# A change to a kernel

A Trainium2 kernel in Tile. Each change is traced through the code before it is run; then its result is given, and at the end why.

## The inputs

From the reference program:

~~~python
D_MODEL = 1024
BATCH = 1
SEQ = 1024
DEPTH = 1
DEC_BATCH = 1
DEC_SEQ = 32
PAST_LEN = 1024
CHUNK = 64
GLA_HEADS = 4
GLA_DK = 128
GLA_DV = 256
GLA_KEY = GLA_HEADS * GLA_DK
GLA_VAL = GLA_HEADS * GLA_DV
GLA_RANK = 16
GLA_TAU = 16.0
CONV_DIM = D_MODEL
CONV_W = 3
D_FF = -(-8 * D_MODEL // (3 * 256)) * 256
N_MOD = 6
EPS = 1e-6
IN_SIZES = (GLA_KEY, GLA_KEY, GLA_VAL, GLA_VAL, GLA_RANK, CONV_DIM, CONV_DIM, CONV_DIM, D_MODEL, D_MODEL)
IN_DIM = sum(IN_SIZES)
kernel_name = 'streaming_gla_shortconv_hybrid'
_drawn_inputs = setup_inputs
def setup_inputs(seed: int = 0) -> dict:
    key = jax.random.key(seed)
    ks = jax.random.split(key, 24)
    f32 = jnp.float32
    D = D_MODEL
    def nrm(k, shape, scale):
        return jax.random.normal(k, shape, f32) * scale
    return {
        'x_prompt': nrm(ks[0], (BATCH, SEQ, D), 1.0),
        'x_sample': nrm(ks[1], (DEC_BATCH, DEC_SEQ, D), 1.0),
        'c_prompt': nrm(ks[2], (BATCH, D), 1.0),
        'c_sample': nrm(ks[3], (DEC_BATCH, D), 1.0),
        'state_gla': nrm(ks[4], (DEPTH, DEC_BATCH, GLA_HEADS, GLA_DK, GLA_DV), 0.5),
        'cache_conv': nrm(ks[5], (DEPTH, DEC_BATCH, CONV_W - 1, CONV_DIM), 1.0),
        'w_mod': nrm(ks[6], (DEPTH, D, N_MOD * D), 0.5 * D ** -0.5),
        'b_mod': nrm(ks[7], (DEPTH, N_MOD * D), 0.02),
        'norm1_g': 1.0 + nrm(ks[8], (DEPTH, D), 0.02),
        'w_in': nrm(ks[9], (DEPTH, D, IN_DIM), D ** -0.5),
        'w_alpha': nrm(ks[10], (DEPTH, GLA_RANK, GLA_KEY), GLA_RANK ** -0.5),
        'b_alpha': nrm(ks[11], (DEPTH, GLA_KEY), 0.02),
        'gla_norm_g': 1.0 + nrm(ks[12], (DEPTH, GLA_DV), 0.02),
        'w_gla_out': nrm(ks[13], (DEPTH, GLA_VAL, D), GLA_VAL ** -0.5),
        'conv_w': nrm(ks[14], (DEPTH, CONV_W, CONV_DIM), CONV_W ** -0.5),
        'conv_b': nrm(ks[15], (DEPTH, CONV_DIM), 0.02),
        'w_conv_out': nrm(ks[16], (DEPTH, CONV_DIM, D), CONV_DIM ** -0.5),
        'w_o': nrm(ks[17], (DEPTH, D, D), D ** -0.5),
        'norm2_g': 1.0 + nrm(ks[18], (DEPTH, D), 0.02),
        'w_ffn_in': nrm(ks[19], (DEPTH, D, 2 * D_FF), D ** -0.5),
        'w_ffn_out': nrm(ks[20], (DEPTH, D_FF, D), D_FF ** -0.5),
        'norm_f_g': 1.0 + nrm(ks[21], (D,), 0.02),
    }
def setup_inputs(seed=0):
    import zlib
    import numpy as np
    out = dict(_drawn_inputs(seed))
    spreads = {}
    factors = {'b_alpha': 5.162, 'gla_norm_g': 8.0, 'conv_b': 8.0, 'norm2_g': 5.624, 'norm_f_g': 2.766}
    for name, (base, spread) in spreads.items():
        noise = np.random.default_rng([zlib.crc32(name.encode()), seed]).standard_normal(out[name].shape)
        drawn = base * np.exp(spread * noise) if base else spread * noise
        out[name] = __import__('jax').numpy.asarray(drawn.astype(out[name].dtype))
    for name, factor in factors.items():
        out[name] = (out[name] * factor).astype(out[name].dtype)
    return out
~~~

## The kernel

This version passes the check below. Parts that the changes do not touch are left out, as marked.

~~~python
from contextlib import ExitStack
import concourse.bass as bass
import concourse.tile as tile
from concourse import mybir
from concourse._compat import with_exitstack
F32 = mybir.dt.float32
F32R = mybir.dt.float32r
U8 = mybir.dt.uint8
AF = mybir.ActivationFunctionType
ALU = mybir.AluOpType
P = 128
D = 1024
KT = D // P
S = 1024
DS = 32
T = S + DS
NB = 3
BO = (0, 384, 768, T)
BW = 384
H = 4
DK = 128
DV = 256
RANK = 16
DFF = 2816
FT = DFF // P
EPS = 1e-6
QSCALE = DK ** -0.5
ITAU = 1.0 / 16.0
LEVELS = (64, 32, 16, 8, 4, 2, 1)
PARTS = (5, 5, 6, 6)
DVE_ADD = (5,)
KKB = 3
VSB = 1
EBB = 2
NRM = 5
DGL = 4
SSETS = 1
DTB = 1
ORDER2 = "p0 p1 p2 p3 p4 p5 p6 p7 s0 s1 w0 s2 s3 w1 s4 h0 h1 h2 s5 h3 s6 h4 s7 h5 h6 h7 c1".split()
W_LO = ('dve', 'pool')
W1_LO = ('pool', 'dve', 'pool', 'pool')
ORDER = "x0 w0 c0 m0 x1 c1 m1 x2 w1 x3 c2 m2 x4 w2 w3 g0 c4 c3 g1 x5 m3 m4 x6 x7 s0 s1 g2 g3 c5 m5 c7 c6 m6 g4 m7 g5 g6 g7".split()
Q0, K0, G0, CB0, CC0, CH0, GA0, GB0 = 0, 4, 8, 16, 24, 32, 40, 48
def blk(b):
    return slice(BO[b], BO[b + 1])
def wd(b):
    return BO[b + 1] - BO[b]
def segs(b):
    lo, hi = BO[b], BO[b + 1]
    if hi <= S:
        return [(lo, hi, 0)]
    return [(lo, S, 0), (S, hi, 1)]
# ... lines 53 to 81 left out
):
    nc = tc.nc
    const = ctx.enter_context(tc.tile_pool(name="const", bufs=1))
    wp = ctx.enter_context(tc.tile_pool(name="wp", bufs=2))
    r1 = ctx.enter_context(tc.tile_pool(name="r1", bufs=16))
    psm = ctx.enter_context(tc.tile_pool(name="psm", bufs=4, space=bass.MemoryType.PSUM))
    psx = ctx.enter_context(tc.tile_pool(name="psx", bufs=4, space=bass.MemoryType.PSUM))
    dram = ctx.enter_context(tc.tile_pool(name="dram", bufs=1, space=bass.MemoryType.DRAM))
    def f(t):
        return t.bitcast(F32)
    q_d = dram.tile([P, H, T], F32, name="q_d")
    k_d = dram.tile([P, H, T], F32, name="k_d")
    b_d = dram.tile([P, H, T], F32, name="b_d")
    v_d = dram.tile([T, H * DV], F32, name="v_d")
    o_d = dram.tile([P, 2 * H, T], F32, name="o_d")
    c_d = [dram.tile([P, T], F32, name=f"c_d{j}") for j in range(KT)]
    mg_d = [dram.tile([P, T], F32, name=f"mg_d{j}") for j in range(KT)]
    sb_d = [dram.tile([P, T], F32, name=f"sb_d{j}") for j in range(KT)]
    ident = const.tile([P, P], F32, name="ident")
    ones = const.tile([P, P], F32, name="ones")
    masks = const.tile([P, 2 * len(LEVELS) + 1, P], U8, name="masks")
    epst = const.tile([P, 1], F32, name="epst")
    bmod = const.tile([P, 48], F32, name="bmod")
    ngs = const.tile([P, 3, KT], F32, name="ngs")
    glag = const.tile([P, 2], F32, name="glag")
    convp = const.tile([P, 4, KT], F32, name="convp")
    balpha = const.tile([P, H], F32, name="balpha")
    mods = const.tile([P, 2, 48], F32, name="mods")
    cco = const.tile([P, 2, KT, 2], F32, name="cco")
    nc.vector.memset(ones, 1.0)
    nc.vector.memset(epst, EPS)
    def mm(ps, lhsT, rhs, start, stop):
        nc.tensor.matmul(ps, lhsT, rhs, start=start, stop=stop)
    def split(raw, hi, lo, hi_eng="act", lo_eng="pool"):
        if hi_eng == "act":
            nc.scalar.copy(hi, raw)
        else:
            nc.vector.tensor_copy(hi, raw)
        if lo_eng == "pool":
            nc.gpsimd.tensor_tensor(lo, raw, f(hi), op=ALU.subtract)
        else:
            nc.vector.tensor_tensor(lo, raw, f(hi), op=ALU.subtract)
    uid = [0]
    def nm(s):
        uid[0] += 1
        return f"{s}_{uid[0]}"
    pin = [False]
    def load(dst, src):
        ins = nc.sync.dma_start(dst, src)
        if pin[0]:
            tc.keep_in_program_order(ins)
    def load_w(ap, nk=KT, w=P, hi_eng="act", lo_eng="pool", raw=None, hl=None):
        if raw is None:
            raw = wp.tile([P, nk, w], F32, tag="raw", name=nm("raw"), bufs=2)
        if hl is None:
            hi = wp.tile([P, nk, w], F32R, tag="whi", name=nm("whi"), bufs=3)
            lo = wp.tile([P, nk, w], F32R, tag="wlo", name=nm("wlo"), bufs=3)
        else:
            hi, lo = hl
        load(raw, ap)
        split(raw, hi, lo, hi_eng, lo_eng)
        return hi, lo
    def gemm_block(ps, w, act, b, ks):
        hi, lo = w
        n = len(ks)
        for i, k in enumerate(ks):
            ah, al = act[k]
            mm(ps[:, : wd(b)], hi[:, k, :], ah[:, blk(b)], i == 0, False)
            mm(ps[:, : wd(b)], hi[:, k, :], al[:, blk(b)], False, False)
            mm(ps[:, : wd(b)], lo[:, k, :], ah[:, blk(b)], False, i == n - 1)
    def gemm(w, act, evac, nk=KT, blocks=range(NB)):
        for b in blocks:
            ps = psm.tile([P, 512], F32, tag="m", name=nm("ps"))
            gemm_block(ps, w, act, b, list(range(nk)))
            evac(b, ps[:, : wd(b)])
    with tc.tile_pool(name="p1", bufs=1) as p1:
        SL = "s"
        NSL = 9
        cb = p1.tile([P, 2, D], F32, name="cb")
        b1 = const.tile([P, KT], F32, name="b1")
        am1 = const.tile([P, 2, KT], F32, name="am1")
        am2 = const.tile([P, 2, KT], F32, name="am2")
# ... lines 164 to 166 left out
        warm = p1.tile([P, 1], F32, name="warm")
        nc.scalar.activation(warm, epst, AF.Sqrt)
        nc.vector.tensor_scalar(b1, bmod[:, 8:16], 1.0, None, op0=ALU.add)
        def cond(s):
            if s:
                load(cb[:, s, :], c_row[:, s * D : (s + 1) * D].to_broadcast([P, D]))
                return
            crow = p1.tile([1, D], F32, tag="wm", name=nm("crow"), bufs=5)
            load(crow, c_row[:, s * D : (s + 1) * D])
            for i in range(2):
                ps = psm.tile([P, 512], F32, tag="m", name=nm("pscb"))
                mm(ps, ones[0:1, :], crow[:, i * 512 : (i + 1) * 512], True, True)
                nc.vector.tensor_copy(cb[:, s, i * 512 : (i + 1) * 512], ps)
        pin[0] = True
        cond(0)
        def mod_tile(j, s=None):
            wm = p1.tile([P, D], F32, tag="wm", name=nm("wm"), bufs=5)
            load(wm, w_modT[j])
            for st in (0, 1) if s is None else (s,):
                junk = p1.tile([P, D], F32, tag="junk", name=nm("junk"), bufs=1)
                nc.vector.tensor_tensor_reduce(
                    junk, wm, cb[:, st, :], 1.0, 0.0, ALU.mult, ALU.add, mods[:, st, j : j + 1]
                )
        def scale_col(k, s):
            mod_tile(8 + k, s)
            nc.vector.tensor_scalar(
                am1[:, s, k : k + 1], mods[:, s, 8 + k : 9 + k], b1[:, k : k + 1], ngs[:, 0, k : k + 1],
                op0=ALU.add, op1=ALU.mult,
            )
        def shift_col(k, s):
            mod_tile(k, s)
            nc.vector.tensor_tensor(mods[:, s, k : k + 1], mods[:, s, k : k + 1], bmod[:, k : k + 1], op=ALU.add)
        HW = BO[2]
        xs, sqs, xm, ws = [], [], [], []
        ssq0 = p1.tile([P, T], F32, tag="sq", name="ssq0", bufs=4)
        def load_x(k):
            x = p1.tile([P, T], F32, tag=SL, name=f"x{k}", bufs=NSL)
            load(x, xT[k])
            xs.append(x)
            if k == 0:
                nc.scalar.activation(ssq0, x, AF.Square)
                sqs.append(ssq0)
                return
            sq = p1.tile([P, T], F32, tag="sq", name=nm("sq"), bufs=4)
            nc.scalar.activation(sq, x, AF.Square)
            (nc.vector if k in DVE_ADD else nc.gpsimd).tensor_tensor(ssq0, ssq0, sq, op=ALU.add)
        def scaled(k):
            hi, lo = (r1.tile([P, HW], F32R, tag="r1", name=nm("xm")) for _ in range(2))
            nc.scalar.activation(hi, xs[k][:, :HW], AF.Copy, scale=am1[:, 0, k : k + 1])
            nc.vector.scalar_tensor_tensor(
                lo, xs[k][:, :HW], am1[:, 0, k : k + 1], f(hi), op0=ALU.mult, op1=ALU.subtract
            )
            xm.append((hi, lo))
        def kmajor(pss, w3, act, k):
            ah, al = act
            for (i, b), t in pss.items():
                hi, lo = w3[i]
                ps = t[:, : wd(b)]
                mm(ps, hi[:, k, :], ah[:, blk(b)], k == 0, False)
                mm(ps, hi[:, k, :], al[:, blk(b)], False, False)
                mm(ps, lo[:, k, :], ah[:, blk(b)], False, k == KT - 1)
        def banks(keys):
            return {(i, b): ((psm, psx)[b]).tile([P, 512], F32, tag="mx"[b], name=nm("psk")) for i, b in keys}
        msc = p1.tile([P, 9], F32, name="msc")
        nc.gpsimd.memset(msc, 1.0)
        rstds = []
        def sums():
            psq = psx.tile([P, 512], F32, tag="x", name="psq")
            for c in range(9):
                n = min(P, T - c * P)
                for i, sq in enumerate(sqs):
                    mm(psq[:n, c : c + 1], sq[:, c * P : c * P + n], ones[:, 0:1], i == 0, i == len(sqs) - 1)
            nc.scalar.activation(msc[:, 0:8], psq[:, 0:8], AF.Sqrt, bias=epst, scale=1.0 / D)
            nc.scalar.activation(msc[:DS, 8:9], psq[:DS, 8:9], AF.Sqrt, bias=epst[:DS], scale=1.0 / D)
            nc.vector.reciprocal(msc, msc)
        def spread():
            rstd = p1.tile([P, T], F32, tag="sq", name="rstd", bufs=4)
            rstds.append(rstd)
            for c0, c1 in ((0, 4), (4, 8), (8, 9)):
                psb = psx.tile([P, 512], F32, tag="x", name=nm("psb"))
                n = min(P, T - c0 * P)
                for c in range(c0, c1):
                    mm(psb[:, (c - c0) * P : (c - c0) * P + n], msc[:, c : c + 1].to_broadcast([P, P]), ident[:, :n], True, True)
                w = (c1 - c0 - 1) * P + n
                nc.scalar.copy(rstd[:, c0 * P : c0 * P + w], psb[:, :w])
        pss = banks(((0, 0), (0, 1), (1, 0), (1, 1), (2, 0), (2, 1), (3, 0)))
        for item in ORDER:
# ... lines 254 to 260 left out
            elif kind == "w":
                hl = [p1.tile([P, KT, P], F32R, name=nm("hl")) for _ in range(2)] if k == 3 else None
# ... lines 263 to 269 left out
        xsm = p1.tile([P, KT, DS], F32, name="xsm")
        hs = p1.tile([P, KT, 2, DS], F32R, name="hs")
        def modulate_sample(k):
            xr, (hi, lo) = xsm[:, k, :], h[k]
            bias, scale = mods[:, 1, k : k + 1], am1[:, 1, k : k + 1]
            nc.scalar.activation(hi[:, S:T], xr, AF.Identity, bias=bias, scale=scale)
            nc.scalar.activation(xr, xr, AF.Identity, bias=bias, scale=scale)
            nc.vector.tensor_tensor(lo[:, S:T], xr, f(hi[:, S:T]), op=ALU.subtract)
            nc.gpsimd.tensor_copy(hs[:, k, 0, :], f(hi[:, S:T]))
            nc.gpsimd.tensor_copy(hs[:, k, 1, :], f(lo[:, S:T]))
        stk = []
        for i in range(4):
            tag, bufs = ("sq", 4) if i < 3 else (SL, NSL)
            stk.append(p1.tile([P, T], F32, tag=tag, name=nm("st"), bufs=bufs))
# ... lines 284 to 286 left out
        for item in ORDER2:
# ... lines 288 to 296 left out
            else:
                hi, lo = (r1.tile([P, T + 2], F32R, tag="r1", name=nm("h")) for _ in range(2))
# ... lines 299 to 311 left out
        def evac_to(dst_d, hd, scale):
            st = p1.tile([P, T], F32, tag=SL, name=nm("st"), bufs=NSL)
            def ev(b, ps):
                nc.scalar.activation(st[:, blk(b)], ps, AF.Copy, scale=scale)
                if b == NB - 1:
                    nc.scalar.dma_start(dst_d[:, hd, :], st)
            return ev
        pss = banks(((0, 1), (1, 0), (1, 1), (2, 0), (2, 1)))
# ... lines 320 to 328 left out
        war = p1.tile([P, KT, RANK], F32, tag="wm", name="war", bufs=5)
        wa = p1.tile([P, KT, 6, RANK], F32R, name="wa")
# ... lines 331 to 335 left out
        alr = p1.tile([6 * RANK, H * DK], F32, tag="wm", name="alr", bufs=5)
        al = p1.tile([6 * RANK, H * DK], F32R, name="al")
# ... lines 338 to 349 left out
        A = p1.tile([6 * RANK, T], F32R, tag="sq", name="A", bufs=4)
        for b in range(NB):
# ... lines 352 to 354 left out
            ps = psm.tile([P, 512], F32, tag="m", name=nm("psa"))
# ... lines 356 to 365 left out
        for m0, m1 in ((0, 8), (8, 15)):
            mf = p1.tile([P, 8, P], F32, tag="wm", name=nm("mf"), bufs=5)
            nc.scalar.dma_start(mf[:, : m1 - m0, :], masks_in[:, m0:m1, :])
            nc.vector.tensor_copy(masks[:, m0:m1, :], mf[:, : m1 - m0, :])
        cm = p1.tile([P, T], F32, tag=SL, name="cm", bufs=NSL)
        nc.vector.memset(cm, 1.0)
        nc.vector.memset(cm[:, 0 : S + 1 : P], 0.0)
        def decay(hd):
            ta = p1.tile([P, T], F32, tag=SL, name=nm("ta"), bufs=NSL)
            tb = p1.tile([P, T], F32, tag=SL, name=nm("tb"), bufs=NSL)
            for b in range(NB):
                ps = psx.tile([P, 512], F32, tag="x", name=nm("psl"))
# ... lines 378 to 386 left out
            td = p1.tile([P, T], F32, tag=SL, name=nm("td"), bufs=NSL)
# ... lines 388 to 395 left out
        def some_mods(n):
            for _ in range(n):
                if later:
                    mod_tile(later.pop(0))
        def head_tail(i):
            hi, lo = load_w(w_in[K0 + i])
            st = stk[i]
            ps = psm.tile([P, 512], F32, tag="m", name=nm("ps"))
# ... lines 404 to 409 left out
            bc = p1.tile([P, 1], F32, tag="bc", name=nm("bc"), bufs=2)
# ... lines 411 to 415 left out
        def group_tail(i):
            gemm(load_w(w_in[Q0 + i]), h, evq[i], blocks=(2,))
        tails = [(group_tail, i) for i in range(2)] + [(head_tail, i) for i in range(4)]
        for hd in range(H):
            decay(hd)
            vw = []
            for half in range(2):
                raw = wp.tile([P, 4, DV], F32, tag="raw", name=nm("vraw"), bufs=2)
                hi = wp.tile([P, 4, DV], F32R, tag="whi", name=nm("vhi"), bufs=3)
                lo = wp.tile([P, 4, DV], F32R, tag="wlo", name=nm("vlo"), bufs=3)
# ... lines 426 to 428 left out
            for tt in range(9):
                n = P if tt < 8 else DS
                sl = slice(tt * P, tt * P + n)
                ps = psm.tile([P, 512], F32, tag="m", name=nm("psv"))
# ... lines 433 to 445 left out
                vst = p1.tile([P, DV], F32, tag="vst", name=nm("vst"), bufs=3)
# ... lines 447 to 462 left out
    sh2 = [mods[:, s, 24:32] for s in range(2)]
    g1c = [mods[:, s, 16:24] for s in range(2)]
    g2c = [mods[:, s, 40:48] for s in range(2)]
    with tc.tile_pool(name="gl", bufs=1) as gl:
        ones_r = gl.tile([P, P], F32R, name="ones_r")
        nc.vector.tensor_copy(ones_r, ones)
        def mview(mask_index, heads):
            return masks[:, mask_index : mask_index + 1, :].to_broadcast([P, heads, P])
        s_sb = []
        for i in range(SSETS):
            pr = []
            for ab in range(2):
                t = gl.tile([P, H, P], F32, name=f"s_sb{i}{ab}")
# ... lines 476 to 478 left out
        def gt(shape, tag, bufs, dt=F32):
            return gl.tile(shape, dt, tag=tag, name=nm(tag), bufs=bufs)
        def transpose_k(kk):
            pst = psx.tile([P, 512], F32, tag="x", name=nm("pst"))
            for hd in range(H):
                nc.tensor.transpose(pst[:, hd * P : (hd + 1) * P], kk[:, hd, :], ident)
            hi, lo = (gt([P, H, P], "kk", KKB, F32R) for _ in range(2))
            hf, lf = (t.rearrange("p h n -> p (h n)") for t in (hi, lo))
            nc.scalar.copy(hf, pst)
            nc.vector.tensor_tensor(lf, pst, f(hf), op=ALU.subtract)
            return hi, lo
        def split_v(v):
            hi, lo = gt([P, H * DV], "vhi", VSB, F32R), gt([P, H * DV], "vlo", VSB, F32R)
            split(v, hi, lo, "act", "pool")
            return hi, lo
        def state_update(old, decay, kt, v):
            new = gt([P, H, DV], "state", 1) if old is None else old
            (kh, kl), (vh, vl) = kt, v
            for hp in range(2):
                psn = psx.tile([P, 512], F32, tag="x", name=nm("psn"))
# ... lines 499 to 514 left out
        def norm_sq(psos, n):
            sq = [gt([P, 512], "nrm", NRM) for _ in range(2)]
            for hf in range(2):
                nc.scalar.activation(sq[hf][:, :n], psos[hf][:, :n], AF.Square)
            ms = sq[0][:, :n]
            nc.vector.tensor_tensor(ms, ms, sq[1][:, :n], op=ALU.add)
            hi, lo = (gt([P, 512], "nrm", NRM, F32R) for _ in range(2))
            nc.scalar.copy(hi[:, :n], ms)
            nc.gpsimd.tensor_tensor(lo[:, :n], ms, f(hi[:, :n]), op=ALU.subtract)
            return sq + [hi, lo]
        def norm_out(sq, psos, n, dsts):
            ms = sq[0][:, :n]
            pms = psx.tile([P, 512], F32, tag="x", name=nm("pms"))
# ... lines 528 to 547 left out
        def sample():
# ... lines 549 to 570 left out
                def v3(ap):
                    return ap.rearrange("p (n s) -> p n s", s=2 * m)
# ... lines 573 to 594 left out
            for w in (work[:3], work[3:]):
                yield
                for kk, qq, mi in w:
                    ps = psx.tile([P, 512], F32, tag="x", name=nm("pss"))
# ... lines 599 to 602 left out
            for hf in range(2):
                pso = psx.tile([P, 512], F32, tag="x", name=nm("psos"))
# ... lines 605 to 609 left out
            pst = psx.tile([P, 512], F32, tag="x", name=nm("psts"))
# ... lines 611 to 617 left out
            for hp in range(2):
                psn = psx.tile([P, 512], F32, tag="x", name=nm("psns"))
# ... lines 620 to 627 left out
        def load_pair(pr):
# ... lines 629 to 632 left out
            BB = gt([P, 2, H, P], "bb", 1)
# ... lines 634 to 651 left out
            def v3(ap):
                return ap.rearrange("p h (n s) -> p (h n) s", s=2 * m)
            def v4(ap):
                return ap.rearrange("p a h (n s) -> p (a h n) s", s=2 * m)
# ... lines 656 to 685 left out
        def prep_diag(pair, ab):
            Z0, Z1, _, _ = pair
            kk, qq = (Z0[:, 0], Z1[:, 1]) if ab == 0 else (Z1[:, 0], Z0[:, 1])
            prod = gt([P, 512], "nrm", NRM)
            hi, lo = (gt([P, 512], "nrm", NRM, F32R) for _ in range(2))
            nc.gpsimd.tensor_tensor(prod.rearrange("p (h n) -> p h n", h=H), kk, qq, op=ALU.mult)
            split(prod, hi, lo, "act", "pool")
            return hi, lo
        def out_chunk(v, sc, qs, state):
            psos = []
            for hf in range(2):
                pso = psx.tile([P, 512], F32, tag="x", name=nm("pso"))
                for hd in range(H):
                    po = pso[:, hd * P : (hd + 1) * P]
                    c0 = hd * DV + hf * P
                    mm(po, v[:, c0 : c0 + P], sc[:, hd, :], True, state is None)
                    if state is not None:
                        mm(po, state[:, hd, hf * P : (hf + 1) * P], qs[:, hd, :], False, True)
                psos.append(pso)
            return psos, norm_sq(psos, 512)
        def finish_chunk(psos, sq, t0):
            oT = gt([P, 2 * H, P], "oT", 1)
            norm_out(sq, psos, 512, [oT[:, hf : 2 * H : 2, :] for hf in range(2)])
            nc.scalar.dma_start(o_d[:, :, t0 : t0 + P], oT)
        def prompt():
# ... lines 711 to 714 left out
            for pr in range(npair):
                Z0, Z1, BB, vs = pair
                SS = s_sb[pr % SSETS]
                for li in range(len(LEVELS)):
# ... lines 719 to 722 left out
                    ps = psx.tile([P, 512], F32, tag="x", name=nm("pslv"))
# ... lines 724 to 732 left out
                for ab in range(2):
                    ps = psx.tile([P, 512], F32, tag="x", name=nm("psdg"))
# ... lines 735 to 752 left out
        UE = T + 4
        def csegs(b):
            out = []
            for lo in range(BO[b], BO[b + 1], P):
                hi = min(lo + P, BO[b + 1])
                def nat(t, o, lo=lo, hi=hi):
                    if lo >= S:
                        return t[:, lo + 2 + o : hi + 2 + o]
                    v = t[:, lo + o : hi + o]
                    return v[:, ::-1] if (lo // P) % 2 else v
                out.append((lo, hi, nat))
            return out
        def conv():
            for j in range(KT):
# ... lines 767 to 769 left out
                def ev_cc(b, ps, ccs=ccs):
                    nc.scalar.copy(ccs[:, blk(b)], ps)
                def ev_ch(b, ps, ccs=ccs, u=u):
                    for lo, hi, nat in csegs(b):
                        nc.vector.tensor_tensor(nat(u, 2), ps[:, lo - BO[b] : hi - BO[b]], ccs[:, lo:hi], op=ALU.mult)
# ... lines 775 to 788 left out
                def ev_cb(b, ps, acc=acc, j=j, ccs=ccs):
                    for lo, hi, nat in csegs(b):
                        nc.vector.tensor_tensor(ccs[:, lo:hi], ps[:, lo - BO[b] : hi - BO[b]], nat(acc, 0), op=ALU.mult)
                    if b == NB - 1:
                        nc.scalar.dma_start(c_d[j], ccs[:, :T])
                yield from gemm_steps(load_w(w_in[CB0 + j]), h, ev_cb)
        def gemm_steps(w, act, evac):
            for b in range(NB):
                gemm(w, act, evac, blocks=(b,))
                yield
        def gla():
            yield from sample()
            yield from prompt()
        filler = conv()
        for _ in gla():
            next(filler, None)
        for _ in filler:
            pass
        nc.scalar.dma_start(cc_out, cco.rearrange("p s j r -> p (s j r)"))
    r2 = ctx.enter_context(tc.tile_pool(name="r2", bufs=1))
    def big(i):
        tag, bufs = ("a", 12) if i < 12 else ("x", 8)
        return r2.tile([P, T], F32R, tag=tag, name=nm("g"), bufs=bufs)
    def bt(b, tag, bufs=2):
        return r2.tile([P, BW], F32, tag=tag, name=nm(tag), bufs=bufs)[:, : wd(b)]
    og = []
    for j in range(KT):
        hi, lo = big(2 * j), big(2 * j + 1)
        og.append((hi, lo))
        def ev_g(b, ps, j=j, hi=hi, lo=lo):
            o = bt(b, "o")
            nc.sync.dma_start(o, o_d[:, j, blk(b)])
            sg = bt(b, "t")
            nc.scalar.activation(sg, ps, AF.Silu)
            nc.vector.tensor_tensor(sg, sg, o, op=ALU.mult)
            split(sg, hi[:, blk(b)], lo[:, blk(b)], "act", "dve")
        gemm(load_w(w_in[G0 + j]), h, ev_g)
    def gemm2(wa, acta, eva, wb, actb, evb, hook=None):
        for b in range(NB):
            if hook is not None and b == NB - 1:
                hook()
            psa = psm.tile([P, 512], F32, tag="m", name=nm("ps"))
            gemm_block(psa, wa, acta, b, list(range(KT)))
            t = eva(b, psa[:, : wd(b)])
            psb = psm.tile([P, 512], F32, tag="m", name=nm("ps"))
            gemm_block(psb, wb, actb, b, list(range(KT)))
            evb(b, psb[:, : wd(b)], t)
    for j in range(KT):
        def ev_ga(b, ps):
            sa = bt(b, "sa")
            nc.scalar.activation(sa, ps, AF.Sigmoid)
            return sa
        def ev_ya(b, ps, sa, j=j):
            nc.vector.tensor_tensor(sa, ps, sa, op=ALU.mult)
            nc.scalar.dma_start(mg_d[j][:, blk(b)], sa)
        gemm2(load_w(w_in[GA0 + j]), h, ev_ga, load_w(w_gla_out[j]), og, ev_ya)
    cpair = []
    for j in range(KT):
        def ev_gb(b, ps, j=j):
            sb = bt(b, "sa")
            nc.scalar.activation(sb, ps, AF.Sigmoid)
            nc.scalar.dma_start(sb_d[j][:, blk(b)], sb)
        gemm(load_w(w_in[GB0 + j]), h, ev_gb)
        hi, lo = big(2 * j), big(2 * j + 1)
        for b in range(NB):
            craw = bt(b, "sq", 3)
            nc.sync.dma_start(craw, c_d[j][:, blk(b)])
            split(craw, hi[:, blk(b)], lo[:, blk(b)], "act", "pool")
        cpair.append((hi, lo))
    mp = []
    for j in range(KT):
        hi = r1.tile([P, T], F32R, tag="r1", name=nm("mhi"))
        lo = r1.tile([P, T], F32R, tag="r1", name=nm("mlo"))
        def ev_yb(b, ps, j=j, hi=hi, lo=lo):
            sb, mg = bt(b, "sm", 4), bt(b, "sm", 4)
            nc.sync.dma_start(sb, sb_d[j][:, blk(b)])
            nc.sync.dma_start(mg, mg_d[j][:, blk(b)])
            nc.vector.tensor_tensor(sb, ps, sb, op=ALU.mult)
            nc.vector.tensor_tensor(sb, sb, mg, op=ALU.add)
            split(sb, hi[:, blk(b)], lo[:, blk(b)], "act", "dve")
        gemm(load_w(w_conv_out[j]), cpair, ev_yb)
        mp.append((hi, lo))
    def add_gated(dst, src, ps, gate, j, b):
        for lo, hi, s in segs(b):
            nc.vector.scalar_tensor_tensor(
                dst[:, lo:hi], ps[:, lo - BO[b] : hi - BO[b]], gate[s][:, j : j + 1], src[:, lo - src_off(src, b) : hi - src_off(src, b)],
                op0=ALU.mult, op1=ALU.add,
            )
    def src_off(src, b):
        return BO[b] if src.shape[-1] < T else 0
    ssq, ssq_last = [None] * NB, []
    def sq_acc(x, b, first, apart=False):
        q2 = bt(b, "t")
        nc.scalar.activation(q2, x[:, blk(b)], AF.Square)
        if apart:
            ssq_last.append(q2)
        elif first:
            ssq[b] = bt(b, "sq", 3)
            nc.vector.tensor_copy(ssq[b], q2)
        else:
            nc.vector.tensor_tensor(ssq[b], ssq[b], q2, op=ALU.add)
    def inv_rms(b):
        ps = psx.tile([P, 512], F32, tag="x", name=nm("pss"))
        parts = [ssq[b]] + ssq_last
        for i, part in enumerate(parts):
            mm(ps[:, : wd(b)], ones, part, i == 0, i == len(parts) - 1)
        r = bt(b, "sq", 3)
        nc.scalar.activation(r, ps[:, : wd(b)], AF.Sqrt, bias=epst, scale=1.0 / D)
        nc.vector.reciprocal(r, r)
        return r
    h2 = []
    for k in range(KT):
        if k < 6:
            h2.append((big(0), big(0)))
        else:
            h2.append(tuple(r1.tile([P, T], F32R, tag="r1", name=nm("hh")) for _ in range(2)))
    rs2 = {}
    def norm2(b, ks):
        if b not in rs2:
            rs2[b] = inv_rms(b)
        r = rs2[b]
        for k in ks:
            hi, lo = h2[k]
            xr = bt(b, "o")
            for a0, a1, s in segs(b):
                sl = slice(a0 - BO[b], a1 - BO[b])
                sh = sh2[s][:, k : k + 1]
                nc.vector.scalar_tensor_tensor(
                    xr[:, sl], x1[k][:, a0:a1], am2[:, s, k : k + 1], r[:, sl], op0=ALU.mult, op1=ALU.mult
                )
                nc.scalar.activation(hi[:, a0:a1], xr[:, sl], AF.Identity, bias=sh)
                nc.vector.scalar_tensor_tensor(
                    lo[:, a0:a1], xr[:, sl], sh, f(hi[:, a0:a1]), op0=ALU.add, op1=ALU.subtract
                )
    x1 = [r2.tile([P, T], F32, tag="x", name=nm("x1"), bufs=8) for _ in range(KT)]
    for pb in range(NB):
        for j in range(KT):
            def ev_o(b, ps, j=j):
                xb = bt(b, "xb")
                nc.sync.dma_start(xb, xT[j][:, blk(b)])
                add_gated(x1[j], xb, ps, g1c, j, b)
                sq_acc(x1[j], b, j == 0)
            gemm(load_w(w_o[j]), mp, ev_o, blocks=(pb,))
        if pb < NB - 1:
            norm2(pb, range(6))
    rs2[NB - 1] = inv_rms(NB - 1)
    for b in range(NB - 1):
        norm2(b, (6, 7))
    def finish(b, last):
        r = inv_rms(b)
        for g in ((0, 1), (2, 3), (4, 5), (6, 7)):
            n = wd(b)
            yt = r1.tile([P, T], F32, tag="r1", name=nm("yt"))[:, : 2 * n]
            for i, j in enumerate(g):
                xv = x1[j][:, blk(b)]
                yv = yt[:, i * n : (i + 1) * n]
                if last:
                    eng = nc.gpsimd if j in (3, 5, 7) else nc.vector
                    eng.tensor_tensor(yv, xv, r, op=ALU.mult)
                else:
                    nc.vector.scalar_tensor_tensor(yv, xv, ngs[:, 2, j : j + 1], r, op0=ALU.mult, op1=ALU.mult)
            (nc.sync if last else nc.scalar).dma_start(
                y_out[g[0] : g[-1] + 1, :, blk(b)].rearrange("j p n -> p j n"),
                yt.rearrange("p (j n) -> p j n", n=n),
            )
    f0 = 0
    for part, nf in enumerate(PARTS):
        final = part == len(PARTS) - 1
        ap = []
        for i in range(nf):
            fi = f0 + i
            hi, lo = (r1.tile([P, T], F32R, tag="r1", name=nm("a")) for _ in range(2))
            def ev_gt(b, ps):
                sg = bt(b, "sa")
                nc.scalar.activation(sg, ps, AF.Silu)
                return sg
            def ev_up(b, ps, sg, hi=hi, lo=lo):
                nc.vector.tensor_tensor(sg, ps, sg, op=ALU.mult)
                split(sg, hi[:, blk(b)], lo[:, blk(b)], "act", "pool")
            gemm2(load_w(w_ffn_in[fi]), h2, ev_gt, load_w(w_ffn_in[FT + fi]), h2, ev_up,
                  hook=(lambda: norm2(NB - 1, range(KT))) if fi == 0 else None)
            ap.append((hi, lo))
        held = {}
        def w_last(j):
            if j not in held:
                hl = None
                if final and j >= 3:
                    hl = [r2.tile([P, nf, P], F32R, tag="a", name=nm("wl"), bufs=12) for _ in range(2)]
                held[j] = load_w(w_ffn_out[j, :, f0 : f0 + nf, :], nk=nf, hl=hl)
            return held[j]
        for bs in ((0,), (1,), (2,)) if final else (range(NB),):
            for j in range(KT):
                def ev_f(b, ps, j=j):
                    add_gated(x1[j], x1[j], ps, g2c, j, b)
                    if final:
                        sq_acc(x1[j], b, j == 0, b == NB - 1 and j == KT - 1)
                        if b == NB - 1:
                            xv = x1[j][:, blk(b)]
                            nc.scalar.activation(xv, xv, AF.Copy, scale=ngs[:, 2, j : j + 1])
# ... lines 988 to 992 left out
def kernel(**inputs):
# ... lines 994 to 997 left out
    def c(a):
        return np.ascontiguousarray(a)
    def pack(w):
        k, n = w.shape
        return c(w.reshape(k // P, P, n // P, P).transpose(2, 1, 0, 3))
    def cols(v):
        return c(v.reshape(-1, P).T)
# ... lines 1005 to 1015 left out
        same = (pos[:, None] // (2 * m)) == (pos[None, :] // (2 * m))
# ... lines 1017 to 1020 left out
    arrays = {
# ... lines 1022 to 1029 left out
        "w_alpha": c(np.tile(g["w_alpha"][0], (6, 1))),
# ... lines 1031 to 1047 left out
    args = [
        nc.dram_tensor("in_" + n, t.shape, mybir.dt.from_np(t.dtype), kind="ExternalInput").ap()
        for n, t in arrays.items()
    ]
    args += [nc.dram_tensor("out_" + n, s, F32, kind="ExternalOutput").ap() for n, s in outs.items()]
# ... lines 1053 to 1066 left out
~~~

## The check

Each version is built for the chip and then run in the instruction-level simulator with its race detector on. The run must end, and the outputs must be finite and agree with the reference within bounds. A version can fail by a data race, a semaphore race, a deadlock, NaN or inf, wrong values, a read of memory that it has not written, or a refusal by the build. The simulator fills memory that was never written with NaN and refuses most reads of bytes that still belong to an earlier tile. Tile gives a tile its slot at its first write; tiles of one tag take their slots in the order in which the code first writes them, while other ready work may be reordered; a deadlock over slots is found when the kernel is built. The race detector takes semaphore waits and drains, with what follows from them, as order. Queue order serves between TensorE's matmuls and transposes, except in the row-tile case below; on another engine it does not order a compute instruction's write after an earlier compute instruction's read, whatever the distance. It also counts as data races, when nothing orders them, two engines on one PSUM bank and 32-partition quadrant, reads included; two matmuls from different row tiles of one tiling mode into one bank and quadrant; and two Pool instructions in which different Q7 cores both read or both write the same 16 partitions, the cores being counted from each operand's start partition. A wait on an engine's compute instruction covers its earlier compute instructions. Most reads of SBUF or PSUM bytes last written under another tensor's name are refused, padding included.

## Change 1, to the kernel above

~~~diff
--- before.py
+++ after.py
@@ -27,7 +27,11 @@
 QSCALE = DK ** -0.5
 ITAU = 1.0 / 16.0
 LEVELS = (64, 32, 16, 8, 4, 2, 1)
-PARTS = (5, 5, 6, 6)
+PARTS = (4, 6, 6, 6)
+CW = 264
+NCH = T // CW
+NE = 8
+NDT = 7
 DVE_ADD = (5,)
 KKB = 3
 VSB = 1
@@ -45,11 +49,8 @@
     return slice(BO[b], BO[b + 1])
 def wd(b):
     return BO[b + 1] - BO[b]
-def segs(b):
-    lo, hi = BO[b], BO[b + 1]
-    if hi <= S:
-        return [(lo, hi, 0)]
-    return [(lo, S, 0), (S, hi, 1)]
+def ck(c):
+    return slice(c * CW, (c + 1) * CW)
 @with_exitstack
 def hybrid_trunk(
     ctx: ExitStack,
@@ -809,133 +810,246 @@
     def big(i):
         tag, bufs = ("a", 12) if i < 12 else ("x", 8)
         return r2.tile([P, T], F32R, tag=tag, name=nm("g"), bufs=bufs)
-    def bt(b, tag, bufs=2):
-        return r2.tile([P, BW], F32, tag=tag, name=nm(tag), bufs=bufs)[:, : wd(b)]
-    og = []
+    cpair = []
+    with tc.tile_pool(name="t3", bufs=1) as t3:
+        def bt(b, tag, bufs=2):
+            return t3.tile([P, BW], F32, tag=tag, name=nm(tag), bufs=bufs)[:, : wd(b)]
+        og = []
+        for j in range(KT):
+            hi, lo = big(2 * j), big(2 * j + 1)
+            og.append((hi, lo))
+            def ev_g(b, ps, j=j, hi=hi, lo=lo):
+                o = bt(b, "o")
+                nc.sync.dma_start(o, o_d[:, j, blk(b)])
+                sg = bt(b, "t")
+                nc.scalar.activation(sg, ps, AF.Silu)
+                nc.vector.tensor_tensor(sg, sg, o, op=ALU.mult)
+                split(sg, hi[:, blk(b)], lo[:, blk(b)], "act", "dve")
+            gemm(load_w(w_in[G0 + j]), h, ev_g)
+        for j in range(KT):
+            wa, wb = load_w(w_in[GA0 + j]), load_w(w_gla_out[j])
+            for b in range(NB):
+                psa = psm.tile([P, 512], F32, tag="m", name=nm("ps"))
+                gemm_block(psa, wa, h, b, list(range(KT)))
+                sa = bt(b, "sa")
+                nc.scalar.activation(sa, psa[:, : wd(b)], AF.Sigmoid)
+                psb = psm.tile([P, 512], F32, tag="m", name=nm("ps"))
+                gemm_block(psb, wb, og, b, list(range(KT)))
+                nc.vector.tensor_tensor(sa, psb[:, : wd(b)], sa, op=ALU.mult)
+                nc.scalar.dma_start(mg_d[j][:, blk(b)], sa)
+        for j in range(KT):
+            def ev_gb(b, ps, j=j):
+                sb = bt(b, "sa")
+                nc.scalar.activation(sb, ps, AF.Sigmoid)
+                nc.scalar.dma_start(sb_d[j][:, blk(b)], sb)
+            gemm(load_w(w_in[GB0 + j]), h, ev_gb)
+            hi, lo = big(2 * j), big(2 * j + 1)
+            for b in range(NB):
+                craw = bt(b, "sq", 3)
+                nc.sync.dma_start(craw, c_d[j][:, blk(b)])
+                split(craw, hi[:, blk(b)], lo[:, blk(b)], "act", "pool")
+            cpair.append((hi, lo))
+    t4 = ctx.enter_context(tc.tile_pool(name="t4", bufs=1, reuse_waits="tile"))
+    def td(dt=F32):
+        return t4.tile([P, 2 * CW], dt, tag="d", name=nm("d"), bufs=NDT)
+    def te(dt=F32):
+        return t4.tile([P, CW], dt, tag="e", name=nm("e"), bufs=NE)
+    def gemm_cols(ps, w, act, ks):
+        hi, lo = w
+        n = len(ks)
+        for i, k in enumerate(ks):
+            ah, al = act(k)
+            mm(ps, hi[:, k, :], ah, i == 0, False)
+            mm(ps, hi[:, k, :], al, False, False)
+            mm(ps, lo[:, k, :], ah, False, i == n - 1)
+    def psc():
+        return psm.tile([P, 512], F32, tag="m", name=nm("ps"))[:, :CW]
+    mp = [
+        [tuple(r1.tile([P, 4, CW], F32R, tag="r1", name=nm("mp")) for _ in range(2)) for _ in range(2)]
+        for _ in range(NCH)
+    ]
     for j in range(KT):
-        hi, lo = big(2 * j), big(2 * j + 1)
-        og.append((hi, lo))
-        def ev_g(b, ps, j=j, hi=hi, lo=lo):
-            o = bt(b, "o")
-            nc.sync.dma_start(o, o_d[:, j, blk(b)])
-            sg = bt(b, "t")
-            nc.scalar.activation(sg, ps, AF.Silu)
-            nc.vector.tensor_tensor(sg, sg, o, op=ALU.mult)
-            split(sg, hi[:, blk(b)], lo[:, blk(b)], "act", "dve")
-        gemm(load_w(w_in[G0 + j]), h, ev_g)
-    def gemm2(wa, acta, eva, wb, actb, evb, hook=None):
-        for b in range(NB):
-            if hook is not None and b == NB - 1:
-                hook()
-            psa = psm.tile([P, 512], F32, tag="m", name=nm("ps"))
-            gemm_block(psa, wa, acta, b, list(range(KT)))
-            t = eva(b, psa[:, : wd(b)])
-            psb = psm.tile([P, 512], F32, tag="m", name=nm("ps"))
-            gemm_block(psb, wb, actb, b, list(range(KT)))
-            evb(b, psb[:, : wd(b)], t)
-    for j in range(KT):
-        def ev_ga(b, ps):
-            sa = bt(b, "sa")
-            nc.scalar.activation(sa, ps, AF.Sigmoid)
-            return sa
-        def ev_ya(b, ps, sa, j=j):
-            nc.vector.tensor_tensor(sa, ps, sa, op=ALU.mult)
-            nc.scalar.dma_start(mg_d[j][:, blk(b)], sa)
-        gemm2(load_w(w_in[GA0 + j]), h, ev_ga, load_w(w_gla_out[j]), og, ev_ya)
-    cpair = []
-    for j in range(KT):
-        def ev_gb(b, ps, j=j):
-            sb = bt(b, "sa")
-            nc.scalar.activation(sb, ps, AF.Sigmoid)
-            nc.scalar.dma_start(sb_d[j][:, blk(b)], sb)
-        gemm(load_w(w_in[GB0 + j]), h, ev_gb)
-        hi, lo = big(2 * j), big(2 * j + 1)
-        for b in range(NB):
-            craw = bt(b, "sq", 3)
-            nc.sync.dma_start(craw, c_d[j][:, blk(b)])
-            split(craw, hi[:, blk(b)], lo[:, blk(b)], "act", "pool")
-        cpair.append((hi, lo))
-    mp = []
-    for j in range(KT):
-        hi = r1.tile([P, T], F32R, tag="r1", name=nm("mhi"))
-        lo = r1.tile([P, T], F32R, tag="r1", name=nm("mlo"))
-        def ev_yb(b, ps, j=j, hi=hi, lo=lo):
-            sb, mg = bt(b, "sm", 4), bt(b, "sm", 4)
-            nc.sync.dma_start(sb, sb_d[j][:, blk(b)])
-            nc.sync.dma_start(mg, mg_d[j][:, blk(b)])
+        w = load_w(w_conv_out[j])
+        for c in range(NCH):
+            sb, mg = te(), te()
+            nc.sync.dma_start(sb, sb_d[j][:, ck(c)])
+            nc.sync.dma_start(mg, mg_d[j][:, ck(c)])
+            ps = psc()
+            gemm_cols(ps, w, lambda k: (cpair[k][0][:, ck(c)], cpair[k][1][:, ck(c)]), range(KT))
             nc.vector.tensor_tensor(sb, ps, sb, op=ALU.mult)
             nc.vector.tensor_tensor(sb, sb, mg, op=ALU.add)
-            split(sb, hi[:, blk(b)], lo[:, blk(b)], "act", "dve")
-        gemm(load_w(w_conv_out[j]), cpair, ev_yb)
-        mp.append((hi, lo))
-    def add_gated(dst, src, ps, gate, j, b):
-        for lo, hi, s in segs(b):
+            hi, lo = mp[c][j // 4]
+            split(sb, hi[:, j % 4, :], lo[:, j % 4, :], "act", "dve")
+    x1 = [r2.tile([P, T], F32, tag="x", name=nm("x1"), bufs=8) for _ in range(KT)]
+    ssq, rs = [None] * NCH, [None] * NCH
+    ops = [[None] * 7 for _ in range(2)]
+    def segments(c0, c1):
+        return [(lo, hi, s) for lo, hi, s in ((c0, min(c1, S), 0), (max(c0, S), c1, 1)) if lo < hi]
+    def out_proj(j, w, c):
+        xb = te()
+        nc.sync.dma_start(xb, xT[j][:, ck(c)])
+        ps = psc()
+        gemm_cols(ps, w, lambda k: tuple(t[:, k % 4, :] for t in mp[c][k // 4]), range(KT))
+        for lo, hi, s in segments(c * CW, (c + 1) * CW):
+            sl = slice(lo - c * CW, hi - c * CW)
             nc.vector.scalar_tensor_tensor(
-                dst[:, lo:hi], ps[:, lo - BO[b] : hi - BO[b]], gate[s][:, j : j + 1], src[:, lo - src_off(src, b) : hi - src_off(src, b)],
-                op0=ALU.mult, op1=ALU.add,
+                x1[j][:, lo:hi], ps[:, sl], g1c[s][:, j : j + 1], xb[:, sl], op0=ALU.mult, op1=ALU.add
             )
-    def src_off(src, b):
-        return BO[b] if src.shape[-1] < T else 0
-    ssq, ssq_last = [None] * NB, []
-    def sq_acc(x, b, first, apart=False):
-        q2 = bt(b, "t")
-        nc.scalar.activation(q2, x[:, blk(b)], AF.Square)
+        if j == 0:
+            ssq[c] = te()
+            nc.scalar.activation(ssq[c], x1[j][:, ck(c)], AF.Square)
+        else:
+            q2 = te()
+            nc.scalar.activation(q2, x1[j][:, ck(c)], AF.Square)
+            nc.vector.tensor_tensor(ssq[c], ssq[c], q2, op=ALU.add)
+    def inv_rms(ssqs, n):
+        ps = psx.tile([P, 512], F32, tag="x", name=nm("pss"))
+        for i, part in enumerate(ssqs):
+            mm(ps[:, :n], ones, part, i == 0, i == len(ssqs) - 1)
+        r = td()[:, :n] if n > CW else te()
+        nc.scalar.activation(r, ps[:, :n], AF.Sqrt, bias=epst, scale=1.0 / D)
+        nc.vector.reciprocal(r, r)
+        return r
+    def make_ops(q):
+        for i in range(7):
+            ops[q][i] = []
+            for _ in range(2):
+                if q == 0 and len(ops[q][i]) + 2 * i < 12:
+                    ops[q][i].append(r2.tile([P, 4, CW], F32R, tag="a", name=nm("op"), bufs=12))
+                else:
+                    ops[q][i].append(r1.tile([P, 4, CW], F32R, tag="r1", name=nm("op")))
+    B11, B21, B22, T4, T1, T2, T3 = range(7)
+    def put(q, i, k, src):
+        hi, lo = ops[q][i]
+        nc.scalar.copy(hi[:, k, :], src)
+        nc.vector.tensor_tensor(lo[:, k, :], src, f(hi[:, k, :]), op=ALU.subtract)
+    def prep_ops(q):
+        for k in range(4):
+            hb = [td(), td()]
+            v = [[hb[r][:, e * CW : (e + 1) * CW] for e in range(2)] for r in range(2)]
+            for e in range(2):
+                c = 2 * q + e
+                for r in range(2):
+                    kk = k + 4 * r
+                    nc.gpsimd.tensor_tensor(v[r][e], x1[kk][:, ck(c)], rs[c], op=ALU.mult)
+                    for lo, hi, s in segments(c * CW, (c + 1) * CW):
+                        sl = v[r][e][:, lo - c * CW : hi - c * CW]
+                        nc.vector.tensor_scalar(
+                            sl, sl, am2[:, s, kk : kk + 1], sh2[s][:, kk : kk + 1], op0=ALU.mult, op1=ALU.add
+                        )
+            (b11, b12), (b21, b22) = v
+            put(q, B11, k, b11)
+            put(q, B21, k, b21)
+            ta, tb = td(), td()
+            t1, t2, t3_, t4_ = ta[:, :CW], ta[:, CW:], tb[:, :CW], tb[:, CW:]
+            nc.vector.tensor_tensor(t1, b12, b11, op=ALU.subtract)
+            put(q, T1, k, t1)
+            nc.vector.tensor_tensor(t2, b22, t1, op=ALU.subtract)
+            put(q, T2, k, t2)
+            nc.vector.tensor_tensor(t3_, b22, b12, op=ALU.subtract)
+            put(q, T3, k, t3_)
+            put(q, B22, k, b22)
+            nc.vector.tensor_tensor(t4_, b21, t2, op=ALU.subtract)
+            put(q, T4, k, t4_)
+    for pas in ((0, 1), (2,), (3,)):
+        for j in range(KT):
+            w = load_w(w_o[j], lo_eng="pool" if j % 2 else "dve")
+            for c in pas:
+                out_proj(j, w, c)
+        for c in pas:
+            rs[c] = inv_rms([ssq[c]], CW)
+        if pas == (0, 1):
+            make_ops(0)
+            prep_ops(0)
+    make_ops(1)
+    prep_ops(1)
+    a_d = [dram.tile([P, T], F32, name=f"a_d{i}") for i in range(FT)]
+    gran = [0]
+    def granule(src, lo_eng):
+        gran[0] += 1
+        tag = ("whi", "wlo")[gran[0] % 2]
+        t = wp.tile([P, KT, P], F32R, tag=tag, name=nm("wg"), bufs=3)
+        hi, lo = t[:, :4, :], t[:, 4:, :]
+        nc.scalar.copy(hi, src)
+        lo_eng.tensor_tensor(lo, src, f(hi), op=ALU.subtract)
+        return hi, lo
+    def wsum(x, y, op):
+        t = td()[:, : 4 * P].rearrange("p (k n) -> p k n", k=4)
+        nc.vector.tensor_tensor(t, x, y, op=op)
+        return t
+    def product(ps, w, b, first):
+        (wh, wl), (bh, bl) = w, b
+        for k in range(4):
+            for i, (l, r) in enumerate(((wh, bh), (wh, bl), (wl, bh))):
+                nc.tensor.matmul(
+                    ps, l[:, k, :], r[:, k, :], start=first and k == 0 and i == 0,
+                    stop=k == 3 and i == 2, skip_group_check=True,
+                )
+    def ffn_pair(fi):
+        gt_ = wp.tile([P, KT, P], F32, tag="raw", name=nm("raw"), bufs=2)
+        up_ = wp.tile([P, KT, P], F32, tag="raw", name=nm("raw"), bufs=2)
+        load(gt_, w_ffn_in[fi])
+        load(up_, w_ffn_in[FT + fi])
+        x11, x12, x21, x22 = gt_[:, :4, :], gt_[:, 4:, :], up_[:, :4, :], up_[:, 4:, :]
+        X = [psm.tile([P, 512], F32, tag="m", name=nm("psX"))[:, :CW] for _ in range(2)]
+        V = [psx.tile([P, 512], F32, tag="x", name=nm("psV"))[:, :CW] for _ in range(2)]
+        W = [psx.tile([P, 512], F32, tag="x", name=nm("psW"))[:, :CW] for _ in range(2)]
+        def products(dst, w, i, first):
+            for q in range(2):
+                product(dst[q], w, ops[q][i], first)
+        def copies(src):
+            out = []
+            for q in range(2):
+                t = te()
+                nc.scalar.copy(t, src[q])
+                out.append(t)
+            return out
+        products(X, granule(x11, nc.vector), B11, True)
+        p1 = copies(X)
+        products(W, granule(x12, nc.gpsimd), B21, True)
+        s1 = wsum(x21, x22, ALU.add)
+        s2 = wsum(s1, x11, ALU.subtract)
+        products(X, granule(s2, nc.vector), T2, False)
+        u2 = copies(X)
+        for q in range(2):
+            nc.vector.tensor_tensor(p1[q], W[q], p1[q], op=ALU.add)
+            nc.scalar.activation(p1[q], p1[q], AF.Silu)
+        s3 = wsum(x11, x21, ALU.subtract)
+        products(V, granule(s3, nc.vector), T3, True)
+        products(X, granule(s1, nc.vector), T1, False)
+        u4 = copies(X)
+        a = [td(), td()]
+        for q in range(2):
+            nc.vector.tensor_tensor(a[q][:, CW:], V[q], u4[q], op=ALU.add)
+        s4 = wsum(x12, s2, ALU.subtract)
+        products(X, granule(s4, nc.vector), B22, False)
+        products(V, granule(x22, nc.gpsimd), T4, False)
+        for q in range(2):
+            g2 = te()
+            nc.scalar.activation(g2, X[q], AF.Silu)
+            nc.vector.tensor_tensor(a[q][:, CW:], a[q][:, CW:], g2, op=ALU.mult)
+            nc.vector.tensor_tensor(a[q][:, :CW], V[q], u2[q], op=ALU.add)
+            nc.vector.tensor_tensor(a[q][:, :CW], a[q][:, :CW], p1[q], op=ALU.mult)
+            nc.scalar.dma_start(a_d[fi][:, 2 * q * CW : 2 * (q + 1) * CW], a[q])
+    for fi in range(FT):
+        ffn_pair(fi)
+    def unit(i, tag, dt=F32R):
+        if tag == "r1":
+            return r1.tile([P, T], dt, tag="r1", name=nm("a"))
+        return r2.tile([P, T], dt, tag="a", name=nm("a"), bufs=12)
+    ssq_last = []
+    ssb = [None] * NB
+    def sq_acc(j, b, apart):
+        q2 = td()[:, : wd(b)]
+        nc.scalar.activation(q2, x1[j][:, blk(b)], AF.Square)
         if apart:
             ssq_last.append(q2)
-        elif first:
-            ssq[b] = bt(b, "sq", 3)
-            nc.vector.tensor_copy(ssq[b], q2)
+        elif j == 0:
+            ssb[b] = q2
         else:
-            nc.vector.tensor_tensor(ssq[b], ssq[b], q2, op=ALU.add)
-    def inv_rms(b):
-        ps = psx.tile([P, 512], F32, tag="x", name=nm("pss"))
-        parts = [ssq[b]] + ssq_last
-        for i, part in enumerate(parts):
-            mm(ps[:, : wd(b)], ones, part, i == 0, i == len(parts) - 1)
-        r = bt(b, "sq", 3)
-        nc.scalar.activation(r, ps[:, : wd(b)], AF.Sqrt, bias=epst, scale=1.0 / D)
-        nc.vector.reciprocal(r, r)
-        return r
-    h2 = []
-    for k in range(KT):
-        if k < 6:
-            h2.append((big(0), big(0)))
-        else:
-            h2.append(tuple(r1.tile([P, T], F32R, tag="r1", name=nm("hh")) for _ in range(2)))
-    rs2 = {}
-    def norm2(b, ks):
-        if b not in rs2:
-            rs2[b] = inv_rms(b)
-        r = rs2[b]
-        for k in ks:
-            hi, lo = h2[k]
-            xr = bt(b, "o")
-            for a0, a1, s in segs(b):
-                sl = slice(a0 - BO[b], a1 - BO[b])
-                sh = sh2[s][:, k : k + 1]
-                nc.vector.scalar_tensor_tensor(
-                    xr[:, sl], x1[k][:, a0:a1], am2[:, s, k : k + 1], r[:, sl], op0=ALU.mult, op1=ALU.mult
-                )
-                nc.scalar.activation(hi[:, a0:a1], xr[:, sl], AF.Identity, bias=sh)
-                nc.vector.scalar_tensor_tensor(
-                    lo[:, a0:a1], xr[:, sl], sh, f(hi[:, a0:a1]), op0=ALU.add, op1=ALU.subtract
-                )
-    x1 = [r2.tile([P, T], F32, tag="x", name=nm("x1"), bufs=8) for _ in range(KT)]
-    for pb in range(NB):
-        for j in range(KT):
-            def ev_o(b, ps, j=j):
-                xb = bt(b, "xb")
-                nc.sync.dma_start(xb, xT[j][:, blk(b)])
-                add_gated(x1[j], xb, ps, g1c, j, b)
-                sq_acc(x1[j], b, j == 0)
-            gemm(load_w(w_o[j]), mp, ev_o, blocks=(pb,))
-        if pb < NB - 1:
-            norm2(pb, range(6))
-    rs2[NB - 1] = inv_rms(NB - 1)
-    for b in range(NB - 1):
-        norm2(b, (6, 7))
+            nc.vector.tensor_tensor(ssb[b], ssb[b], q2, op=ALU.add)
     def finish(b, last):
-        r = inv_rms(b)
+        r = inv_rms([ssb[b]] + ssq_last, wd(b))
         for g in ((0, 1), (2, 3), (4, 5), (6, 7)):
             n = wd(b)
             yt = r1.tile([P, T], F32, tag="r1", name=nm("yt"))[:, : 2 * n]
@@ -956,17 +1070,10 @@
         final = part == len(PARTS) - 1
         ap = []
         for i in range(nf):
-            fi = f0 + i
-            hi, lo = (r1.tile([P, T], F32R, tag="r1", name=nm("a")) for _ in range(2))
-            def ev_gt(b, ps):
-                sg = bt(b, "sa")
-                nc.scalar.activation(sg, ps, AF.Silu)
-                return sg
-            def ev_up(b, ps, sg, hi=hi, lo=lo):
-                nc.vector.tensor_tensor(sg, ps, sg, op=ALU.mult)
-                split(sg, hi[:, blk(b)], lo[:, blk(b)], "act", "pool")
-            gemm2(load_w(w_ffn_in[fi]), h2, ev_gt, load_w(w_ffn_in[FT + fi]), h2, ev_up,
-                  hook=(lambda: norm2(NB - 1, range(KT))) if fi == 0 else None)
+            raw = unit(i, "r1" if i % 2 and not final else "a", F32)
+            nc.sync.dma_start(raw, a_d[f0 + i])
+            hi, lo = unit(i, "r1" if final else "a"), unit(i, "r1")
+            split(raw, hi, lo, "act", "dve" if i % 2 else "pool")
             ap.append((hi, lo))
         held = {}
         def w_last(j):
@@ -979,9 +1086,13 @@
         for bs in ((0,), (1,), (2,)) if final else (range(NB),):
             for j in range(KT):
                 def ev_f(b, ps, j=j):
-                    add_gated(x1[j], x1[j], ps, g2c, j, b)
+                    for lo, hi, s in segments(BO[b], BO[b + 1]):
+                        xv = x1[j][:, lo:hi]
+                        nc.vector.scalar_tensor_tensor(
+                            xv, ps[:, lo - BO[b] : hi - BO[b]], g2c[s][:, j : j + 1], xv, op0=ALU.mult, op1=ALU.add
+                        )
                     if final:
-                        sq_acc(x1[j], b, j == 0, b == NB - 1 and j == KT - 1)
+                        sq_acc(j, b, b == NB - 1 and j == KT - 1)
                         if b == NB - 1:
                             xv = x1[j][:, blk(b)]
                             nc.scalar.activation(xv, xv, AF.Copy, scale=ngs[:, 2, j : j + 1])
~~~

### Trace

1. The hunks in order.
 - Constants: `PARTS` becomes (4, 6, 6, 6). New are `CW = 264`, `NCH = 4`, `NE = 8`, `NDT = 7`.
 - `segs` goes and `ck` comes.
 - The `bt` tiles move from `r2` to a scoped pool `t3`. A pool `t4` (tags "d", "e") follows it.
 - `mp` becomes 16 `r1` tiles of [P, 4, 264]. The conv-out and `w_o` products run in 264-column chunks with `te` scratch.
 - `h2`/`norm2` become `ops[q][0..6]` in tags "a" and "r1".
 - FFN-in becomes seven block products in PSUM tiles X (psm), V and W (psx), stored to DRAM `a_d`.
 - The down projection reloads `a_d` and splits it. `sq_acc` and `inv_rms` use `td`.

2. Indices: 4 × 264 = 1056 = T. `segments` for c=0 gives (0,264,0). For c=3 it gives (792,1024,0) and (1024,1056,1). Block 2 gives (768,1024,0) and (1024,1056,1). Every x1 column is written once per j, and `sl` is relative to the chunk. These agree.

3. Does `t4` fit? In bytes per partition:
 - const: 512+512+1920+32+192+96+32+128+32+384+128+32+64+64 = 4128 with 32-byte padding.
 - wp: eight 4096-byte slots, 32768.
 - r1: its largest tile is T+2 columns, 4232 bytes padded to 4256, times 16 = 68096.
 - r2: 20 × 4224 = 84480.
 - t4: 7 × 2112 + 8 × 1056 = 14784 + 8448 = 23232.
 The total is 212704. The Trainium skill's SBUF page gives about 208 KiB usable, 212992. The margin is at most 288 bytes over the printed const tiles. The old `bt` tags took 15 × 1536 = 23040, so growth is only 192. `t3` takes 9 × 1536 = 13824 and is closed before `t4` opens. It fits, narrowly.

4. r1 and "a" slots up to the FFN. `h` holds 16 r1 tiles until the GB0 gemms end; the `mp` tiles first written after that take those 16. `cpair` holds 12 "a" and 4 "x" tiles until the conv-out products end. x1 needs eight "x" slots, four of them already free of `og`. Does `make_ops(0)` overrun? `len(ops[q][i]) + 2 * i < 12` puts i=0..5 in "a" (12 tiles) and T3 in r1 (2). Pass (0, 1) has finished with the eight tiles of mp[0] and mp[1], so two are free. `make_ops(1)` takes 14 r1 after passes 2 and 3: 14 + 2 = 16. The tiles need no later reader to finish first, so no cycle appears.

5. "e" slots. During pass (0, 1), ssq[0], ssq[1], `xb` and `q2` are live; then rs[0], rs[1] replace the sums. Could a long-lived ssq block a rotation? Slots come from a free pool, so short `xb`/`q2` tiles recycle around it. In pass 2, rs[0], rs[1], ssq[2], two xb and two q2 make seven. An FFN trip needs p1, u2, u4 and g2, two each: exactly eight. The next trip's p1 waits on u4's or p1's earlier reads only. No wait runs backward.

6. "d" slots. `prep_ops` uses hb 2 + ta + tb = 4 per k; the next k starts on the three left and gets the fourth when the earlier ones release. An FFN trip writes s1, s2, s3, a0, a1, s4: six of seven. s1's last reader is `granule(s1)`, s2's is `wsum(x12, s2)`. At fi=21 nothing follows but `sq_acc`. A tile partly filled, `td()[:, : 4 * P]`, is read only over its 512 written columns.

7. Operand algebra. `v[r][e]` is row half r (kk = k+4r), column half e. T1=b12−b11, T2=b22−t1, T3=b22−b12, T4=b21−t2. S1=x21+x22, S2=S1−x11, S3=x11−x21, S4=x12−S2. This is Winograd's form with T4 negated, so its product is added.
 - X = x11·B11, copied to p1; W = x12·B21; `W + p1` is C11.
 - X += S2·T2 is copied as u2; X += S1·T1 is copied as u4.
 - V = S3·T3; `V + u4` is C22, read before V grows.
 - X += S4·B22 is C12; V += x22·T4; `V + u2` is C21.
 Gate rows are C11 and C12, up rows are C21 and C22. The code forms silu(C12)·C22 in the right half and C21·silu(C11) in the left. The halves match the `a_d` columns 0..528 and 528..1056 for q = 0, 1.

8. Does accumulation survive a stopped group? `start=first and k == 0 and i == 0` sets the clear only on each bank's first matmul. The PSUM page of the Trainium skill says a matmul without that flag adds where the bit is set, and ACT or DVE accesses do not change bits. Each X, V, W tile fills its own bank (512 fp32), so no other group clears it in between. The 264 columns set are the same in every product. The sums hold.

9. PSUM collisions. The ACT copy of X[0] must precede the next `products(X, …)` write; the same-tile write-after-read is a dependency of the tile tracker, by bank. V's DVE read before `T4` is covered alike. X[1] under PE while X[0] is read lies in another bank. Psx need: W two, V two, four slots; first writes go W then V, whatever the creation order. Psm holds two X per trip of four slots. Each DVE sum has one PSUM input (W/V) and one SBUF input.

10. Engines and dtypes. GpSimd touches only SBUF (`x1 * rs`, splits from raw). All Pool and DVE operands of the new code start at partition 0, so no cross-core or quadrant pairing arises there. F32R operands come from `scalar.copy` or a subtract with F32R output. The `ones` by ssq product is F32 by F32.

11. Granules: x11→wlo, x12→whi, S2→wlo, S3→whi, S1→wlo, S4→whi, x22→wlo, then the parity flips next trip. Each tag has three slots; each granule ends with its products. The two raws per trip fill both "raw" slots; next trip waits for x22's and x12's readers, all earlier in code.

12. `a_d` is written by the scalar queue in halves and read whole by sync; both name the same DRAM tile, so the read is ordered on completion. 22 = 4+6+6+6 rows, each written.

13. Down projection. Parts 0–2: hi in "a" (4, 6, 6), lo in r1, raws alternating. Parts 1 and 2 together need 12 "a" for hi; part 2's raws in "a" (i = 0, 2, 4) release after their splits. Final: hi and lo 12 in r1, four left for `yt`; raws in "a" release after their splits, then wl takes (8−3)·2 = 10 of 12. j=0..2 hold whi/wlo three deep. This closes.

14. Final norm: `ssb[b] = q2` is the accumulator itself, live from j=0 to `inv_rms`, with one q2 beside it; r is a `td` because 384 and 288 exceed CW. `ssq_last` is filled only at b=2, j=7. `finish`'s call is left out, but its arguments are unchanged.

15. `reuse_waits="tile"` and `skip_group_check=True` are options whose handling is not visible. Local names (`td` in `decay`, `p1` in `ffn_pair`, `wa`) shadow without harm.

16. Weighing: no certain fault was found. The remaining hazards are the narrow SBUF margin and somewhat larger rounding from the block sums, held by the three-term splits. The riskiest new access is the accumulation into X after ACT has copied it, closed by `start=first and k == 0 and i == 0` and the tile's own bank. The forecast is a pass.

Verdict before the run: it passes the check (chance of passing: 80 in 100).

### Result

The version passed the check.

## Why change 1 passed

A near version deadlocked:

~~~text
DeadlockException: Deadlock detected!
Tile wl_2520_18933 (needed by I-18937, InstTensorCopy from kernel.py::116) is waiting for a slot of tag 'a' of pool 'r2' (bufs=12); all of that tag's slots are held by a_2471_18703, a_2472_18704, a_2478_18716, a_2480_18721, wl_2500_18817, wl_2501_18818, wl_2505_18846, wl_2506_18847, wl_2510_18875, wl_2511_18876, wl_2515_18904, wl_2516_18905.
If the tiles on a line above must be live at the same time, raise bufs= for their tag or give some of them another tag.
  line 1166, in kernel: with tile.TileContext(nc, schedule_with_timeline_sim=True) as tc:
~~~

From that version to this one (the hunks that bear on the fault; 3 others are left out):

~~~diff
--- before.py
+++ after.py
@@ -1025,19 +1028,14 @@
             g2 = te()
             nc.scalar.activation(g2, X[q], AF.Silu)
-            a = td()
-            nc.vector.tensor_tensor(a[:, CW:], u4[q], g2, op=ALU.mult)
-            nc.vector.tensor_tensor(u2[q], V[q], u2[q], op=ALU.add)
-            nc.vector.tensor_tensor(a[:, :CW], u2[q], p1[q], op=ALU.mult)
-            nc.scalar.dma_start(a_d[fi][:, 2 * q * CW : 2 * (q + 1) * CW], a)
+            nc.vector.tensor_tensor(a[q][:, CW:], a[q][:, CW:], g2, op=ALU.mult)
+            nc.vector.tensor_tensor(a[q][:, :CW], V[q], u2[q], op=ALU.add)
+            nc.vector.tensor_tensor(a[q][:, :CW], a[q][:, :CW], p1[q], op=ALU.mult)
+            nc.scalar.dma_start(a_d[fi][:, 2 * q * CW : 2 * (q + 1) * CW], a[q])
     for fi in range(FT):
         ffn_pair(fi)
-    def unit(i, dt=F32R):
-        if i % 7 < 4:
+    def unit(i, tag, dt=F32R):
+        if tag == "r1":
             return r1.tile([P, T], dt, tag="r1", name=nm("a"))
         return r2.tile([P, T], dt, tag="a", name=nm("a"), bufs=12)
-    nu = [0]
-    def next_unit(dt=F32R):
-        nu[0] += 1
-        return unit(nu[0], dt)
     ssq_last = []
     ssb = [None] * NB
@@ -1073,7 +1071,7 @@
         ap = []
         for i in range(nf):
-            raw = next_unit(F32)
+            raw = unit(i, "r1" if i % 2 and not final else "a", F32)
             nc.sync.dma_start(raw, a_d[f0 + i])
-            hi, lo = next_unit(), next_unit()
+            hi, lo = unit(i, "r1" if final else "a"), unit(i, "r1")
             split(raw, hi, lo, "act", "dve" if i % 2 else "pool")
             ap.append((hi, lo))
~~~

The easiest place to break was tag "a" of `r2` in the last down-projection part. `w_last` stores every weight pair in `held` and uses it again for `((0,), (1,), (2,))`. For `j >= 3` it takes "a" tiles: 5 × 2 = 10 of `bufs=12`. The activations in `ap` also live through all three passes.

`hi, lo = unit(i, "r1" if final else "a"), unit(i, "r1")` puts all 12 final activations in "r1", leaving four of its 16 slots. Beside the `wl` tiles only the raws use "a" there, and each is free once split.

The near version chose with `i % 7 < 4` on a running counter. The first three parts make 16 × 3 = 48 calls, so the final part counts 49 to 66. Its hi/lo tiles at 53, 54, 60 and 62 land in "a". Their spacing is that of a_2471, a_2472, a_2478 and a_2480 in the message. With eight `wl` tiles they fill all 12 slots, and the ninth, wl_2520_18933, waits on tiles that the first pass cannot release, since later passes read them. The demand was 4 + 10 = 14.

The rule, tiles live together in one tag must not exceed its `bufs`, comes from the code and the message.

On a chip. No chip run of this version is shown, and a pass in the simulator leaves that open.

The trace in hindsight. The forecast was right. Step 13 decided it: "12 in r1" and "(8−3)·2 = 10 of 12" both recount correctly, with the raws released after their splits.

Step 6 is false in "nothing follows but `sq_acc`": `inv_rms` also takes a `td` for `r` when n exceeds 264, as step 14 itself says; seven slots still suffice.

The sums of step 3 recount to 212704 bytes, and the build's acceptance settles that doubt. The result also settles, for the checker, the two options in step 15 and the rounding in step 16. Step 14 leaned on the left-out call of `finish`.

To carry over. When tiles kept for several passes share a tag with weights also kept for those passes, count all of them together against that tag's `bufs` in the last part, choosing each tile's tag by its lifetime rather than by a running counter.
